# One layer of S5, HGRN, GLA and SSD mixers with an MLP

A Trainium2 kernel in Tile, and a series of changes to it. Each change is traced through the code, then its result is given.

The kernel processes 1032 token columns in two halves of 512 and 520, and its work is written as generators: `main` runs the input projection, output projection and MLP, while `side` and `side2` run the four mixers. A generator that yields `self.need(...)` goes on only when the named marks are in `self.done`. The large products split both operands into F32R high and low parts and add three TensorE products per block into a one-bank PSUM tile. Projections go to the DRAM tiles `PJ`, the mixers load them back, mostly with `get`, and their results are split into `M`, which `outproj` multiplies. Tile supplies the semaphores and gives out the slots of each tag, such as two for `q8` tiles and four for `pm`.

## The inputs

The reference program's inputs, by name, type and shape:

~~~text
x_prompt: float32 [1, 1024, 1024]
x_sample: float32 [8, 1, 1024]
state_s5_re: float32 [1, 8, 16, 64]
state_s5_im: float32 [1, 8, 16, 64]
state_ssd_conv: float32 [1, 8, 3, 512]
state_ssd: float32 [1, 8, 4, 64, 64]
state_hgrn: float32 [1, 8, 4, 64, 64]
state_gla: float32 [1, 8, 4, 32, 64]
norm_mix_g: float32 [1, 1024]
w_in: float32 [1, 1024, 2836]
s5_lam_re: float32 [1, 16, 64]
s5_lam_im: float32 [1, 16, 64]
s5_log_dt: float32 [1, 16]
s5_b_re: float32 [1, 16, 64, 16]
s5_b_im: float32 [1, 16, 64, 16]
s5_c_re: float32 [1, 16, 16, 64]
s5_c_im: float32 [1, 16, 16, 64]
s5_d: float32 [1, 256]
s5_w_glu: float32 [1, 256, 256]
s5_b_glu: float32 [1, 256]
ssd_conv_w: float32 [1, 4, 512]
ssd_conv_b: float32 [1, 512]
ssd_dt_bias: float32 [1, 4]
ssd_a_log: float32 [1, 4]
ssd_d: float32 [1, 4]
ssd_norm_g: float32 [1, 256]
hg_lb_logits: float32 [1, 256]
hg_norm_g: float32 [1, 256]
gla_w_gk2: float32 [1, 16, 128]
gla_b_gk: float32 [1, 128]
gla_norm_g: float32 [1, 64]
w_out: float32 [1, 1024, 1024]
norm_mlp_g: float32 [1, 1024]
w_up: float32 [1, 1024, 4096]
w_down: float32 [1, 4096, 1024]
norm_final_g: float32 [1024]
~~~

## The kernel

This version passes the check below. Parts that the changes do not touch are left out, as marked.

~~~python
import math
from contextlib import ExitStack
import numpy as np
import concourse.bass as bass
import concourse.tile as tile
from concourse import mybir
F32 = mybir.dt.float32
F32R = mybir.dt.float32r
I32 = mybir.dt.int32
AF = mybir.ActivationFunctionType
OP = mybir.AluOpType
T = 1032
TP = 1024
NS = 8
HW = [512, 520]
H0 = [0, 512]
CK = [[(0, 512)], [(0, 260), (260, 520)]]
WM = 520
EPS = 1e-6
MAGIC = 12582912.0
IN_TILES = {
    'u0': 'u', 'u1': 'u',
    'z0': [(256, 384)], 'z1': [(384, 512)],
    'x0': [(512, 640)], 'x1': [(640, 768)], 'x2': [(768, 896)], 'x3': [(896, 1024)],
    'hq0': [(1028, 1156)], 'hq1': [(1156, 1284)],
    'hf0': [(1284, 1412)], 'hf1': [(1412, 1540)],
    'hi0': [(1540, 1668)], 'hi1': [(1668, 1796)],
    'hg0': [(1796, 1924)], 'hg1': [(1924, 2052)],
    'gq0': [(2052, 2180)], 'gk0': [(2180, 2308)],
    'gv0': [(2308, 2436)], 'gv1': [(2436, 2564)],
    'gg0': [(2564, 2692)], 'gg1': [(2692, 2820)],
}
IN_ORDER = ['u0', 'u1', 'hi0', 'hi1', 'hf0', 'hf1', 'hq0', 'hq1', 'gk0', 'gq0', 'gv0', 'gv1',
            'x0', 'x1', 'x2', 'x3', 'hg0', 'hg1', 'gg0', 'gg1', 'z0', 'z1']
S5_PERM = np.arange(256).reshape(8, 2, 16).transpose(1, 2, 0).reshape(256)
def _layout(items):
    d, o = {}, 0
    for n, w in items:
        d[n] = (o, w)
        o += w
    return d, o
PRM, NPRM = _layout([('g1', 8), ('g2', 8), ('gf', 8), ('cw', 16), ('cb', 4), ('dtb', 4), ('alog', 4),
                     ('dsk', 2), ('sng', 2), ('lbl', 2), ('hng', 2), ('bgk', 1), ('gng', 1), ('wgk', 128)])
PS5, NPS5 = _layout([('lre', 8), ('lim', 8), ('ldt', 8), ('bglu', 2), ('Bre', 128), ('Bim', 128), ('Cre', 128),
                     ('Cim', 128), ('sd', 128), ('dsel', 16), ('iota', 128), ('wglu', 512)])
CST, NCST = _layout([('ident', 128), ('tri', 128), ('mneg', 128), ('o1024', 128), ('bo64', 128), ('o256', 128),
# ... lines 47 to 49 left out
    def put(n, v):
        o, w = CST[n]
        c[:, o:o + w] = v
# ... lines 53 to 70 left out
class Prio:
    def __init__(self, tc, off):
        self.tc, self.off = tc, off
    def __enter__(self):
        self.tc.cur_priority += self.off
    def __exit__(self, *a):
        self.tc.cur_priority -= self.off
def width(ap):
    return int(np.prod(ap.shape[1:]))
class Kern:
    def __init__(self, tc, ctx, I, O):
        self.tc, self.nc, self.ctx, self.I, self.O = tc, tc.nc, ctx, I, O
        self.uid = 0
        self.pe = self.lat = self.dlat = 0.0
    def first(self):
        return Prio(self.tc, -1000000)
    def n(self, s):
        self.uid += 1
        return f"{s}_{self.uid}"
    def b(self, shape, name='t'):
        pool, tag, nb = self.here[:3]
        return pool.tile([128] + list(shape), F32, tag='b' + tag, name=self.n(name), bufs=nb)
    def q8(self, shape, name='t'):
        pool, tag = self.here[:2]
        return pool.tile([128] + list(shape), F32, tag='q' + tag, name=self.n(name), bufs=2)
    def sm(self, shape, tag, dt=F32, bufs=1):
        return self.smp.tile([128] + list(shape), dt, tag=tag, name=self.n(tag), bufs=bufs)
    def px(self, name='px'):
        tags = self.here[3]
        tags.append(tags.pop(0))
        return self.ps.tile([128, 512], F32, tag=tags[0], name=self.n(name), bufs=2)
    def pm(self, name='pm'):
        return self.ps.tile([128, 512], F32, tag='pm', name=self.n(name), bufs=4)
    def prm(self, n):
        o, w = PRM[n]
        return self.PR[:, o:o + w]
    def p5(self, n):
        o, w = PS5[n]
        return self.P5[:, o:o + w]
    def cst(self, n):
        o, w = CST[n]
        return self.CS[:, o:o + w]
    def act(self, out, in_, f=AF.Copy, **k):
        self.lat += 250 + width(out) / 1.2
        return self.nc.scalar.activation(out, in_, f, **k)
    def dve(self, out):
        self.lat += 90 + width(out) / 0.96
    def tt(self, out, a, b_, op=OP.mult):
        self.dve(out)
        return self.nc.vector.tensor_tensor(out, a, b_, op)
    def ts(self, out, a, s1, s2=None, op0=OP.mult, op1=None):
        self.dve(out)
        if s2 is None:
            return self.nc.vector.tensor_scalar(out, a, s1, None, op0=op0)
        return self.nc.vector.tensor_scalar(out, a, s1, s2, op0=op0, op1=op1)
    def stt(self, out, a, s, b_, op0, op1):
        self.dve(out)
        return self.nc.vector.scalar_tensor_tensor(out, a, s, b_, op0=op0, op1=op1)
    def cp(self, out, a):
        self.dve(out)
        return self.nc.vector.tensor_copy(out, a)
    def after(self, inst, other):
        self.tc.add_manual_dep(inst.ins, other.ins.name, mybir.DependencyInfo(mybir.DependencyClass.NoSync, mybir.DependencyReason.DATA),
                               reason='order')
    def mm(self, out, l, r, start=True, stop=True, token=None):
        n, m = width(r), width(l)
        if l.dtype == F32R:
            self.pe += n / 2.4
        elif m > 64:
            self.pe += 426 if n < 128 else 1.7 * n
        else:
            self.pe += max(80, 1.05 * n) if m > 32 else max(34, 0.58 * n)
        i = self.nc.tensor.matmul(out, l, r, start=start, stop=stop)
        if token:
            self.tc.stamp_issue_order_token(i.ins, token)
        return i
    def dma(self, out, in_):
        self.dlat = 3200
        return self.nc.sync.dma_start(out, in_)
    def tr(self, out, in_, k=128, base=0):
        self.pe += 109
        o = CST['ident'][0]
        return self.nc.tensor.transpose(out, in_, self.CS[base:base + k, o + base:o + base + k])
    def split(self, hi, lo, x):
        self.act(hi, x)
        self.tt(lo, x, hi.bitcast(F32), OP.subtract)
    def mixed(self, hf, k, x):
        w = HW[hf]
        if 'dbg' in self.O:
            self.dma(self.O['dbg'][k, :, H0[hf]:H0[hf] + w], x[:, :w])
        if self.M[hf] is None:
            self.dma(self.MX[hf][k], x[:, :w])
            self.stored[hf].append(k)
        else:
            self.mix_split(hf, k, x)
    def mix_split(self, hf, k, x):
        M, w = self.M[hf], HW[hf]
        self.split(M[:, k, :w], M[:, 8 + k, :w], x[:, :w])
    def mix_load(self, hf, ks):
        w = HW[hf]
        for k in ks:
            x = self.mp.tile([128, WM], F32, tag='b', name=self.n('mx'), bufs=13)
            self.dma(x[:, :w], self.MX[hf][k])
            self.mix_split(hf, k, x)
    def wprep(self, src, off=-1000000, parts=1, pool=None, pin=False):
        with Prio(self.tc, off):
            pool, nb = (pool, 4) if pool else (self.wp, 2)
            raw = pool.tile([128, 1024], F32, tag='raw', name=self.n('raw'), bufs=2)
            hi = pool.tile([128, 1024], F32R, tag='hi', name=self.n('hi'), bufs=nb)
            lo = pool.tile([128, 1024], F32R, tag='lo', name=self.n('lo'), bufs=nb)
            for c in range(0, 1024, 1024 // parts):
                c = slice(c, c + 1024 // parts)
                d = self.nc.sync.dma_start(raw[:, c], src[:, c])
                if pin:
                    self.tc.keep_in_program_order(d)
                self.split(hi[:, c], lo[:, c], raw[:, c])
        return hi, lo
    def mm3(self, hf, ps, whi, wlo, xhi, xlo, start, stop):
        for a, (w, x) in enumerate(((whi, xhi), (whi, xlo), (wlo, xhi))):
            for p, (c0, c1) in zip(ps, CK[hf]):
                self.mm(p[:, :c1 - c0], w, x[:, c0:c1], start=start and a == 0, stop=stop and a == 2)
    def rstd(self, out, ssq, newton=True):
        self.act(out, ssq, AF.Ln, bias=self.epsb)
        self.act(out, out, AF.Exp, scale=-0.5)
        if newton:
            n = out.shape[-1]
            t = self.sp.tile([128, 512], F32, tag='nw', name=self.n('nw'), bufs=1)[:, :n]
            self.tt(t, out, out)
            self.stt(t, ssq, EPS, t, OP.add, OP.mult)
            self.ts(t, t, -0.5, 1.5, OP.mult, OP.add)
            self.last = self.tt(out, out, t)
# ... lines 202 to 249 left out
    def wait(self):
        return self.lat * 1.5 + self.dlat + 400
    def need(self, hf, *names):
        return lambda: self.done[hf].issuperset(names)
    def setup(self):
        tc, nc, ctx = self.tc, self.nc, self.ctx
        pool = lambda n, **k: ctx.enter_context(tc.tile_pool(name=n, bufs=1, **k))
# ... lines 257 to 259 left out
        self.hp = pool("hp")
        self.dp = pool("dp", space=bass.MemoryType.DRAM)
        self.ps = pool("ps", space=bass.MemoryType.PSUM)
        self.PR = self.cpool.tile([128, NPRM], F32, name='PR')
        self.CS = self.cpool.tile([128, NCST], F32, name='CS')
        self.MK = self.cpool.tile([128, 80], I32, name='MK')
        with Prio(tc, -4000000):
            nc.sync.dma_start(self.PR, self.I['prm'])
            self.wdl = self.cpool.tile([128, 8, 32], F32, name='wdl')
            nc.sync.dma_start(self.wdl, self.I['w_dl'])
            self.tt(self.wdl, self.wdl, self.prm('g1')[:, :, None].to_broadcast([128, 8, 32]))
        self.epsb = self.cpool.tile([128, 1], F32, name='epsb')
        nc.vector.memset(self.epsb, EPS)
        self.PJ = [{n: self.dp.tile([64, 1024] if n in ('u0', 'u1') else [128, w], F32, name=f'pj{n}{h}') for n in IN_ORDER}
                   for h, w in enumerate(HW)]
        self.XD = [[self.dp.tile([128, w], F32, name=f'xd{h}{n}') for n in range(8)] for h, w in enumerate(HW)]
        self.MX = [[self.dp.tile([128, w], F32, name=f'mx{h}{n}') for n in range(8)] for h, w in enumerate(HW)]
        self.PJS = [self.dp.tile([128, NS], F32, name=f'pjs{s}') for s in range(2)]
        self.rpool = None
        self.steps = [None, None]
        self.stored, self.pdl, self.DL, self.dld = [[], []], [None, None], [None, None], [None, None]
        self.X, self.M, self.done = [None, None], [None, None], [set(), set()]
    def slab(self, name):
        return self.hp.tile([128, 16, WM], F32R, tag='H', name=self.n(name), bufs=1)
    def right(self, name):
        if self.rpool is not None:
            self.rpool.close()
        self.rpool = ExitStack()
        return self.rpool.enter_context(self.tc.tile_pool(name=name, bufs=1, reuse_waits='tile', side='right'))
    def slab_right(self, name):
        return self.right(name).tile([128, 16, WM], F32R, name=name)
    def rows(self, name):
        return self.hp.tile([128, WM], F32, tag='R', name=self.n(name), bufs=2)
    def prep_x(self, hf):
        nc, w = self.nc, HW[hf]
        Hs = self.slab('xB') if hf else self.slab_right('xA')
        self.X[hf] = Hs
        for k in range(8):
            if hf:
                x, sq = (self.sp.tile([128, WM], F32, tag='io', name=self.n(n), bufs=4)[:, :w] for n in ('x', 'sq'))
# ... lines 300 to 304 left out
            else:
                if k in (0, 2, 4):
                    self.W0.append(self.wprep(self.I['w_in'][k // 2], 0, 1 if k else 2))
            g = self.prm('g1')[:, k:k + 1]
            self.act(Hs[:, k, :w], x, AF.Copy, scale=g)
            with Prio(self.tc, 0 if hf else 500000):
                self.act(sq, x, AF.Square)
            self.stt(Hs[:, 8 + k, :w], x, g, Hs[:, k, :w].bitcast(F32), OP.mult, OP.subtract)
            if k == 0:
                dl = self.ps.tile([128, 512], F32, tag='py', name=self.n('dl'), bufs=2)
            for j in range(4):
                self.mm(dl[32 * j:32 * j + 32, :128 + (w - 512) * (j == 3)], self.wdl[:, k], x[:, 128 * j:w if j == 3 else 128 * j + 128],
                        k == 0, k == 7)
            self.pdl[hf] = dl
            yield sq
    def spill_dl(self, hf, R):
        w, dl = HW[hf], self.smp.tile([128, 136], F32, name=f'dl{hf}')
        for j in range(4):
            r, c1 = slice(32 * j, 32 * j + 32), w if j == 3 else 128 * j + 128
            self.tt(dl[r, :c1 - 128 * j], self.pdl[hf][r, :c1 - 128 * j], R[r, 128 * j:c1])
        nc = self.nc
        self.DL[hf], self.dld[hf] = dl, self.dp.tile([128, 136], F32, name=f'dld{hf}')
        nc.gpsimd.dma_start(self.dld[hf][:, :128], dl[:, :128])
        if hf:
            nc.gpsimd.dma_start(self.dld[hf][96:112, 128:136], dl[96:112, 128:136])
        self.done[hf].add('dl')
    def sum_rows(self, hf, ps, x, start, stop):
        for p, (c0, c1) in zip(ps, CK[hf]):
            self.mm(p[:, :c1 - c0], self.cst('o1024'), x[:, c0:c1], start, stop)
    def row_factors(self, hf, ps):
        R = self.rows('R')
        for p, (c0, c1) in zip(ps, CK[hf]):
            self.rstd(R[:, c0:c1], p[:, :c1 - c0])
        return R
    def square_factors(self, hf, ssq):
        ps = [self.px() for _ in CK[hf]]
        self.sum_rows(hf, ps, ssq, True, True)
        with self.first():
            return self.row_factors(hf, ps)
    def product(self, hf, wt, Hs):
        hi, lo = wt
        ps = [self.pm() for _ in CK[hf]]
        w = HW[hf]
        for k in range(8):
            s = slice(k * 128, (k + 1) * 128)
            self.mm3(hf, ps, hi[:, s], lo[:, s], Hs[:, k, :w], Hs[:, 8 + k, :w], k == 0, k == 7)
            yield
        return [(p[:, :c1 - c0], c0, c1) for p, (c0, c1) in zip(ps, CK[hf])]
    def inproj(self, hf):
        Hs, pend = self.X[hf], []
        ssq = self.sp.tile([128, WM], F32, tag='ssq', name=self.n('ssq'), bufs=1) if hf == 0 else None
        pr = [self.ps.tile([128, 512], F32, tag='py', name='pr', bufs=2)] if hf == 0 else None
        for i, name in enumerate(IN_ORDER):
            if hf == 0 and 4 <= i < 12:
                with self.first():
                    sq = next(self.px1)
                    if i == 4:
                        self.cp(ssq, sq)
                    else:
                        self.tt(ssq, ssq, sq, OP.add)
            if hf == 0 and i == 16:
                ps = [self.pm() for _ in CK[1]]
                self.sum_rows(1, ps, ssq, True, True)
                with self.first():
                    self.R1 = self.row_factors(1, ps)
                    self.spill_dl(1, self.R1)
            wt = self.W0.pop(0) if self.W0 else self.wprep(self.I['w_in'][i])
            ps = yield from self.product(hf, wt, Hs)
            if i == 1 and hf == 0:
                self.sum_rows(hf, pr, self.sq0, True, True)
                with self.first():
                    self.R0 = self.row_factors(hf, pr)
                    self.R0_ins = self.last
                    self.spill_dl(0, self.R0)
                self.done[0].add('R0')
            pend.append((name, ps))
            if hf or i >= 2:
                for a in pend:
                    with self.first():
                        self.spill(hf, self.R1 if hf else self.R0, *a)
                pend = []
    def spill(self, hf, R, name, ps):
        nc, w = self.nc, HW[hf]
        e = self.sp.tile([128, WM], F32, tag='io', name=self.n('ev'), bufs=4)
        if name in ('u0', 'u1'):
            for p, c0, c1 in ps:
                n1 = min(c1, 512)
                a, nn = c0 // 4, (n1 - c0) // 4
                o = e[:, :512].rearrange("p (j n) -> p n j", j=4)[:, a:a + nn]
# ... lines 394 to 408 left out
        self.done[hf].add(name)
    def get(self, hf, name):
        t = self.b([WM], name)
        self.dma(t[:, :HW[hf]], self.PJ[hf][name])
        return t
    def s5_setup(self):
        nc, P = self.nc, self.p5
        s5 = self.s5p
        self.P5 = s5.tile([128, NPS5], F32, name='P5')
# ... lines 418 to 445 left out
        self.L = L = s5.tile([128, 2, 8, 5], F32, name='Lpow')
# ... lines 447 to 482 left out
        def cmul(ore, oim, a_re, a_im, b_re, b_im, t1, t2, neg_im=False):
            self.tt(t1, a_re, b_re)
            self.tt(t2, a_im, b_im)
            self.tt(ore, t1, t2, OP.subtract)
            self.tt(t1, a_re, b_im)
            self.tt(t2, a_im, b_re)
            if neg_im:
                self.stt(oim, t1, -1.0, t2, OP.mult, OP.subtract)
            else:
                self.tt(oim, t1, t2, OP.add)
# ... lines 493 to 496 left out
        W = self.q8([2, 8, 128], 'W')
        self.Q = s5.tile([128, 2, 8, 128], F32, name='Q')
# ... lines 499 to 532 left out
        self.sn, self.cs = s5.tile([128, 8, 128], F32, name='sn'), s5.tile([128, 8, 128], F32, name='cs')
# ... lines 534 to 538 left out
        self.m4 = s5.tile([128, 8], F32, name='m4')
        self.ts(a4, ar, 4.0)
        self.aexp(self.m4, a4, w)
        self.G = s5.tile([128, 2, 8, 128], F32, name='G')
# ... lines 543 to 559 left out
        Kd = self.dp.tile([2, 16, 8, 7, 16], F32, name='Kd')
# ... lines 561 to 568 left out
        self.TT = s5.tile([128, 8, 128], F32, name='TT')
# ... lines 570 to 576 left out
        self.hc = s5.tile([128, 2, 8], F32, name='hc')
        self.hl = s5.tile([128, 2, 8], F32, name='hl')
        nc.vector.memset(self.hl, 0.0)
        nc.vector.memset(self.hc, 0.0)
    def s5(self, hf):
        nc = self.nc
        ns = 8 * hf
        N = 128 + ns
        yd = self.dp.tile([128, 8, N], F32, name=f'yd{hf}')
        yield self.need(hf, 'u0', 'u1')
        U = self.q8([8, 128 + 2 * ns], 'U')
# ... lines 588 to 596 left out
        Y = self.q8([8, N], 'Y')
# ... lines 598 to 711 left out
    def vtok(self, v):
        V = self.b([4, 128], 'V')
        p = self.px()
        for c in range(4):
            self.tr(p[:, c * 128:(c + 1) * 128], v[:, c * 128:(c + 1) * 128])
        self.act(V, p.rearrange("p (a b) -> p a b", a=4))
        return V
    def srows(self, vs):
        p = self.px()
        for i in range(2):
            self.tr(p[:8, i * 128:(i + 1) * 128], vs[i][:, 512:520])
        s = self.sm([256], 'srow')
        self.act(s[:8], p[:8, :256])
        return s
    def gated(self, hf, nm, q, k, f, vn, Tp, H, sel, state, o_state, p_state, mixi, gn, gates):
        nc = self.nc
        KD = 128 // H
        w = HW[hf]
        vs = [self.get(hf, n) for n in vn]
        S = self.smp.tile([128, Tp, 5, 64], F32, tag=nm + 'S', name=self.n('S'))
# ... lines 732 to 736 left out
        Q = self.q8([Tp, H, 512], 'Q')
        nc.gpsimd.memset(Q, 0.0)
        yield
        V = [self.vtok(v) for v in vs]
        if hf:
            sv = self.dp.tile([8, 256], F32, name=nm + 'sv')
# ... lines 743 to 757 left out
        D = self.b([16, 32], 'D')
        self.tt(D, self.cst('id32')[:, None, :].to_broadcast([128, 16, 32]), dg[:, :16, None].to_broadcast([128, 16, 32]))
        P = self.q8([16, 128], 'P')
        nc.gpsimd.memset(P, 0.0)
        F = [None] * Tp
# ... lines 763 to 801 left out
        if hf:
            po = self.px('pos')
            sts, qbs = [], []
            for t in range(Tp):
# ... lines 806 to 810 left out
                qb = self.smp.tile([128, H, 8], F32, tag=nm + 'qb', name=self.n('qb'), bufs=Tp)
# ... lines 812 to 845 left out
    def levels(self, t, Tp, H, KD, Q, kt, ft, D, P, F):
# ... lines 847 to 850 left out
        for l in range(7):
# ... lines 852 to 888 left out
            nf = self.smp.tile([128, n2], F32, tag=f'F{l}', name=self.n('F'), bufs=2)
            Fv = Ff.rearrange("p (n two) -> p n two", two=2)
            if H == 2:
                for s in range(H):
                    r = slice(s * KD, s * KD + KD)
                    Qv = Q[r, t, s].rearrange("p (n w) -> p n w", w=2 * m)[:, :, m:]
                    self.tt(Qv, Qv, Fv[r, :, 0:1].to_broadcast([KD, n2, m]))
# ... lines 896 to 904 left out
    def hgrn_setup(self):
        lb, t = self.sm([2], 'lb'), self.sm([2], 'lbt')
        lg = self.prm('lbl')
        self.tt(t, lg, lg, OP.subtract)
        self.act(t, t, AF.Exp)
        self.nc.vector.reciprocal(lb, t)
        self.tt(t, t, lb)
        self.tt(lb, t, t, OP.subtract)
        self.lbf, self.ol = self.sm([2], 'lbf'), self.sm([2], 'lbo')
        self.ts(self.lbf, lb, 1e-30, None, OP.max)
        self.ts(self.ol, lb, -1.0, 1.0, OP.mult, OP.add)
    def hgrn(self, hf):
        yield self.need(hf, 'hf0', 'hf1', 'hq0', 'hq1', 'hi0', 'hi1')
        q, k, f = [], [], []
        w = HW[hf]
        for i in range(2):
            z = self.get(hf, f'hf{i}')
            sp, sn = self.b([WM], 'sp'), self.b([WM], 'sn')
            self.act(sp[:, :w], z[:, :w], AF.Sigmoid)
            self.act(sn[:, :w], z[:, :w], AF.Sigmoid, scale=-1.0)
            self.stt(sp[:, :w], sn[:, :w], self.lbf[:, i:i + 1], sp[:, :w], OP.mult, OP.add)
            self.ts(sn[:, :w], sn[:, :w], self.ol[:, i:i + 1])
            f.append(sp)
            k.append(sn)
        q = [self.get(hf, f'hq{i}') for i in range(2)]
        yield from self.gated(hf, 'hg', q, k, f, ['hi0', 'hi1'], 2, 2, self.cst('sel2'), self.I['st_hg'], self.O['s_hg'], self.O['p_hg'],
                   4, [self.prm('hng')[:, i:i + 1] for i in range(2)], ['hg0', 'hg1'])
    def gla(self, hf):
        w = HW[hf]
        yield self.need(hf, 'dl', 'gq0', 'gk0', 'gv0', 'gv1')
        dl, d = self.b([WM], 'dl'), self.dld[hf]
        self.dma(dl[:16, :512].rearrange("p (j n) -> p j n", j=4), bass.AP(tensor=d.tensor, offset=d.offset, ap=[[136, 16], [4352, 4], [1, 128]]))
        if hf:
            self.dma(dl[:16, 512:520], d[96:112, 128:136])
        yield
        al, t1 = self.b([WM], 'al'), self.b([WM], 'gt')
        bg = self.prm('bgk')
        for c0, c1 in CK[hf]:
            p = self.px()
            self.mm(p[:, :c1 - c0], self.prm('wgk')[:16], dl[:16, c0:c1])
            self.act(t1[:, c0:c1], p[:, :c1 - c0], AF.Abs, bias=bg)
            self.ts(al[:, c0:c1], p[:, :c1 - c0], bg, 0.0, OP.add, OP.min)
        self.act(t1[:, :w], t1[:, :w], AF.Exp, scale=-1.0)
        self.act(t1[:, :w], t1[:, :w], AF.Ln, bias=1.0)
        self.tt(al[:, :w], al[:, :w], t1[:, :w], OP.subtract)
        self.act(al[:, :w], al[:, :w], AF.Exp, scale=1.0 / 16)
        q = self.get(hf, 'gq0')
        self.ts(q[:, :w], q[:, :w], 32.0 ** -0.5)
        k = self.get(hf, 'gk0')
        yield from self.gated(hf, 'gl', [q], [k], [al], ['gv0', 'gv1'], 1, 4, self.cst('sel4'), self.I['st_gl'], self.O['s_gl'],
                   self.O['p_gl'], 6, [self.prm('gng')] * 2, ['gg0', 'gg1'])
    def ssd_setup(self):
        self.halo = self.smp.tile([128, 4, 3], F32, tag='halo', name='halo')
        self.nc.vector.memset(self.halo, 0.0)
        self.da = self.smp.tile([128, 4], F32, tag='da', name='da')
        self.aexp(self.da, self.prm('alog'), 4)
    def ssd_steps(self, hf):
        nc = self.nc
        yield self.need(hf, 'dl')
        dl = self.DL[hf]
        p = self.px()
        self.tr(p[:, :128], dl[:, :128])
        W = 20
        g = lambda n: self.sm([W], 'dt' + n)
        x = g('x')
        nc.vector.memset(x, 0.0)
        dtb = self.prm('dtb')
        self.tt(x[:, :16].rearrange("p (c h) -> p c h", h=4), p[:, :128].rearrange("p (c m) -> p c m", m=32)[:, :, 16:20],
                dtb[:, None, :].to_broadcast([128, 4, 4]), OP.add)
        if hf:
            self.tr(p[:8, 128:160], dl[96:128, 128:136], 32, 96)
            self.tt(x[:8, 16:], p[:8, 144:148], dtb[:8], OP.add)
        nx, e, d, s, s2, y, dt_ = (g(c) for c in 'nedsqyt')
        self.ts(nx, x, -1.0)
        self.tt(nx, nx, x, OP.min)
        self.aexp(e, nx, W)
        self.ts(d, e, 2.0, None, OP.add)
        nc.vector.reciprocal(d, d)
        self.tt(s, e, d)
        self.tt(s2, s, s)
        self.ts(y, s2, 2.0 / 15, 2.0 / 13, OP.mult, OP.add)
        for j in (11, 9, 7, 5, 3, 1):
            self.tt(y, y, s2)
            self.ts(y, y, 2.0 / j, None, OP.add)
        self.tt(y, y, s)
        self.stt(dt_, x, 0.0, y, OP.max, OP.add)
        la = g('l')
        v = lambda t: t.rearrange("p (c h) -> p c h", h=4)
        self.stt(v(la), v(dt_), -1.0, self.da[:, None, :].to_broadcast([128, 5, 4]), OP.mult, OP.mult)
        yield
        p = self.px()
        self.mm(p[:, 0:16], self.cst('tri'), la[:, :16])
        self.mm(p[:, 64:80], self.cst('ones'), la[:, :16])
        cum, tot, wt = g('c'), g('o'), g('w')
        self.cp(cum[:, :16], p[:, 0:16])
        self.cp(tot[:, :16], p[:, 64:80])
        self.tt(wt[:, :16], tot[:, :16], cum[:, :16], OP.subtract)
        self.act(wt[:, :16], wt[:, :16], AF.Exp)
        dec = self.sm([4, 2], 'dec')
        tv = tot[:, :16].rearrange("p (c g s) -> p c g s", g=2, s=2)
        for g_ in range(2):
            r = slice(64 * g_, 64 * g_ + 64)
            self.act(dec[r], tv[r, :, g_], AF.Exp)
        yield
        p = self.px()
        self.tr(p[:16, :128], cum[:, :16])
        cr = self.sm([128], 'cr')
        self.cp(cr[:16], p[:16, :128])
        cd = self.dp.tile([16, 128], F32, name=f'cd{hf}')
        self.dma(cd, cr[:16])
        self.steps[hf] = dt_, la, cum, wt, dec, cd
        self.done[hf].add('steps')
    def ssd(self, hf):
# ... lines 1018 to 1045 left out
        X, B, C = xa[:2], xa[2], xa[3]
        dt_, la, cum, wt, dec, cd = self.steps[hf]
        E = self.q8([16, 128], 'E')
# ... lines 1049 to 1061 left out
        S = self.smp.tile([128, 5, 2, 64], F32, tag='ssS', name=self.n('S'))
# ... lines 1063 to 1102 left out
        for g_ in range(2):
            pa, pi = self.px('pa'), self.px('pi')
            for c in range(4):
                for s_ in range(2):
                    h = 2 * g_ + s_
                    self.mm(pa[64 * s_:64 * s_ + 64, c * 128:(c + 1) * 128], V[:, c, h * 64:h * 64 + 64], E[:, c * 4 + h])
            r = slice(64 * g_, 64 * g_ + 64)
            for c in range(4):
                self.mm(pi[:, c * 128:(c + 1) * 128], S[r, c].rearrange("p s v -> p (s v)"), C[r, c * 128:(c + 1) * 128])
# ... lines 1112 to 1114 left out
        if hf:
# ... lines 1116 to 1120 left out
            sd = self.dp.tile([8, 256], F32, name='ssdv')
            dd = self.dp.tile([8, 4], F32, name='ssdd')
# ... lines 1123 to 1125 left out
            for g_ in range(2):
                self.dma(db[64 * g_:64 * g_ + 64], bass.AP(tensor=dd.tensor, offset=dd.offset + g_ * 2, ap=[[0, 64], [4, 8], [1, 2]]))
            pos = self.px('pos')
            cb = self.sm([2, 8], 'scb')
            nc.vector.memset(cb, 0.0)
            for g_ in range(2):
                r = slice(64 * g_, 64 * g_ + 64)
                self.cp(cb[r, g_], C[r, 512:520])
            for s_ in range(2):
                st, vb = self.b([8, 64], 'sst'), self.b([8, 64], 'svb')
                self.dma(st, self.I['st_ssd'][:, s_])
                for g_ in range(2):
                    self.dma(vb[64 * g_:64 * g_ + 64], bass.AP(tensor=sd.tensor, offset=sd.offset + (2 * g_ + s_) * 64,
                                                               ap=[[0, 64], [256, 8], [1, 64]]))
                self.tt(st, st, db[:, :, s_:s_ + 1].to_broadcast([128, 8, 64]))
                self.tt(vb, vb, B[:, 512:520, None].to_broadcast([128, 8, 64]))
# ... lines 1142 to 1145 left out
                for b_ in range(8):
                    self.mm(out[:, :, b_], st[:, b_], cb[:, :, b_])
            for g_ in range(2):
                self.act(y[g_][:, 512:520], pos[:, g_ * 8:g_ * 8 + 8])
        sq = []
        yield self.need(hf, 'z0', 'z1')
        for g_ in range(2):
            z = self.get(hf, f'z{g_}')
            self.stt(y[g_][:, :w], X[g_][:, :w], self.prm('dsk')[:, g_:g_ + 1], y[g_][:, :w], OP.mult, OP.add)
            self.tt(y[g_][:, :w], y[g_][:, :w], z[:, :w])
            q = self.b([WM], 'ysq')
            self.act(q[:, :w], y[g_][:, :w], AF.Square)
            sq.append(q)
        yield
        rs = self.b([WM], 'yrs')
        for c0, c1 in CK[hf]:
            p = self.px()
            for g_ in range(2):
                self.mm(p[:, :c1 - c0], self.cst('o256'), sq[g_][:, c0:c1], g_ == 0, g_ == 1)
            self.rstd(rs[:, c0:c1], p[:, :c1 - c0], newton=False)
        for g_ in range(2):
            self.stt(y[g_][:, :w], y[g_][:, :w], self.prm('sng')[:, g_:g_ + 1], rs[:, :w], OP.mult, OP.mult)
            self.mixed(hf, 2 + g_, y[g_])
    def sumsq(self, hf, x, n, ssq):
        w = HW[hf]
        if n == 0:
            self.act(ssq[:, :w], x, AF.Square)
        else:
            sq = self.sp.tile([128, WM], F32, tag='io', name=self.n('sq'), bufs=4)
            self.act(sq[:, :w], x, AF.Square)
            self.tt(ssq[:, :w], ssq[:, :w], sq[:, :w], OP.add)
    def outproj(self, hf):
        nc, w = self.nc, HW[hf]
        H2 = self.slab('h2')
        ssq = self.sp.tile([128, WM], F32, tag='ssq', name=self.n('ssq'), bufs=1)
        for n in range(8):
            wt = self.wprep(self.I['w_out'][n])
            x = self.sp.tile([128, WM], F32, tag='io', name=self.n('x2'), bufs=4)[:, :w]
            nc.sync.dma_start(x, self.I['xT'][n, :, H0[hf]:H0[hf] + w])
            ps = yield from self.product(hf, wt, self.M[hf])
            with self.first():
                for p, c0, c1 in ps:
                    self.tt(x[:, c0:c1], p, x[:, c0:c1], OP.add)
                g = self.prm('g2')[:, n:n + 1]
                self.act(H2[:, n, :w], x, AF.Copy, scale=g)
                self.stt(H2[:, 8 + n, :w], x, g, H2[:, n, :w].bitcast(F32), OP.mult, OP.subtract)
                self.sumsq(hf, x, n, ssq)
                nc.gpsimd.dma_start(self.XD[hf][n], x)
        return H2, ssq
    def mlp(self, hf, H2, ssq):
        nc, w = self.nc, HW[hf]
        X2 = self.fp.tile([128, 8, WM], F32, tag='X2', name=self.n('X2'), bufs=1)
        for n in range(8):
            nc.sync.dma_start(X2[:, n, :w], self.XD[hf][n])
        R = None
        for fb in range(8):
            A = []
            for f in range(4):
                wt = self.wprep(self.I['w_up'][fb * 4 + f])
                a = self.fp.tile([128, 2, WM], F32R, tag='a', name=self.n('a'), bufs=4)
                ps = yield from self.product(hf, wt, H2)
                if R is None:
                    R = self.square_factors(hf, ssq)
                with self.first():
                    for p, c0, c1 in ps:
                        r = self.sp.tile([128, WM], F32, tag='io', name=self.n('r'), bufs=4)[:, :c1 - c0]
# ... lines 1212 to 1218 left out
            for q in range(4):
                hi, lo = self.wprep(self.I['w_dn'][fb, q])
                pp = [[self.pm() if n2 == 0 or not hf else self.px() for _ in CK[hf]] for n2 in range(2)]
                for n2, f0, f1 in ((0, 0, 3), (1, 0, 3), (0, 3, 4), (1, 3, 4)) if q == 0 else ((0, 0, 4), (1, 0, 4)):
                    for f in range(f0, f1):
                        s = slice(n2 * 512 + f * 128, n2 * 512 + f * 128 + 128)
                        self.mm3(hf, pp[n2], hi[:, s], lo[:, s], A[f][:, 0, :w], A[f][:, 1, :w], f == 0, f == 3)
                        yield
                    if f1 == 4:
# ... lines 1228 to 1231 left out
        ssq = self.sp.tile([128, WM], F32, tag='ssq', name=self.n('ssq'), bufs=1)
# ... lines 1233 to 1237 left out
        R = self.square_factors(hf, ssq)
# ... lines 1239 to 1242 left out
    def close(self, A, X2, ssq):
        nc = self.nc
        W = [self.wprep(self.I['w_dn'][7, q], pool=self.late, pin=True) for q in range(4)]
        for c0, c1 in CK[1]:
            for n in range(8):
                hi, lo = W[n // 2]
                p = self.pm()[:, :c1 - c0]
                for f in range(4):
                    s = slice(n % 2 * 512 + f * 128, n % 2 * 512 + f * 128 + 128)
                    for a, (wt, i) in enumerate(((hi, 0), (hi, 1), (lo, 0))):
                        self.mm(p, wt[:, s], A[f][:, i, c0:c1], f == 0 and a == 0, f == 3 and a == 2)
                yield
                x = X2[:, n, c0:c1]
                sq = ssq[:, c0:c1] if n == 0 else self.sp.tile([128, WM], F32, tag='io', name=self.n('sq'), bufs=4)[:, c0:c1]
                with self.first():
                    self.tt(x, p, x, OP.add)
                    self.act(sq, x, AF.Square)
                    if 0 < n < 7:
                        self.tt(ssq[:, c0:c1], ssq[:, c0:c1], sq, OP.add)
                    self.act(x, x, AF.Copy, scale=self.prm('gf')[:, n:n + 1])
            p = self.px()[:, :c1 - c0]
            self.mm(p, self.cst('o1024'), ssq[:, c0:c1], True, False)
            self.mm(p, self.cst('o1024'), sq, False, True)
            with self.first():
                R = self.rows('R')[:, c0:c1]
# ... lines 1268 to 1272 left out
    def main(self):
        yield from self.inproj(0)
        self.yp = self.right('yp')
        self.done[0].add('yp')
        yield from self.inproj(1)
        yield self.need(0, 'mix')
        a = yield from self.outproj(0)
        self.fp = self.right('fp')
        yield from self.mlp(0, *a)
        yield self.need(1, 'mix')
        self.tc.keep_in_program_order(self.nc.scalar.preload_act_table_set('natural_log_exp_and_others'))
        a = yield from self.outproj(1)
        self.mid.close()
        self.late = self.ctx.enter_context(self.tc.tile_pool(name="late", bufs=1, reuse_waits='tile'))
        yield from self.mlp(1, *a)
    def side(self):
        yield from self.s5_setup()
        self.hgrn_setup()
        self.ssd_setup()
        yield from self.s5(0)
        yield from self.hgrn(0)
        yield from self.ssd(0)
        self.done[0].add('ssd')
        yield from self.s5(1)
        self.s5p_close()
        mb = self.mid.enter_context(self.tc.tile_pool(name="mb", bufs=1, reuse_waits='tile'))
        self.M[1] = mb.tile([128, 16, WM], F32R, name='mixB')
        self.mix_load(1, self.stored[1])
        self.here[3][:] = ['px', 'py']
        yield [self.hgrn(1), self.ssd_steps(1)]
        yield from self.gla(1)
        yield from self.ssd(1)
        self.done[1].add('mix')
    def side2(self):
        yield self.need(0, 'yp')
        self.here[0] = self.yp
        yield from self.ssd_steps(0)
        yield from self.gla(0)
        self.M[0] = self.slab_right('mixA')
        self.mix_load(0, self.stored[0])
        yield self.need(0, 'ssd')
        self.done[0].add('mix')
    def run(self):
        tc = self.tc
        self.setup()
        es = self.ctx
        self.smp = es.enter_context(tc.tile_pool(name="smp", bufs=1))
        self.carry = {n: self.smp.tile([128, t, 64], F32, tag='ca' + n, name='ca' + n) for n, t in (('hg', 2), ('gl', 1), ('ss', 2))}
        self.mid = mid = ExitStack()
        self.mp = mid.enter_context(tc.tile_pool(name="mp", bufs=1))
        e5 = ExitStack()
        self.s5p = e5.enter_context(tc.tile_pool(name="s5p", bufs=1))
# ... lines 1325 to 1337 left out
OUTS = {
# ... lines 1339 to 1342 left out
def lay_in(d):
    f = np.float32
    A = lambda n: np.asarray(d[n])
# ... lines 1346 to 1350 left out
    tiles = []
    for n in IN_ORDER:
        rs = IN_TILES[n]
        if rs == 'u':
# ... lines 1355 to 1368 left out
    ch = lambda v, k: v.reshape(k, 128).T
    pr = np.zeros((128, NPRM), f)
    def put(n, v):
        o, wd = PRM[n]
        pr[:, o:o + wd] = v
    put('g1', ch(A('norm_mix_g')[0], 8))
    put('g2', ch(A('norm_mlp_g')[0], 8))
# ... lines 1376 to 1380 left out
    put('dsk', ch(np.repeat(A('ssd_d')[0], 64), 2))
    put('sng', ch(A('ssd_norm_g')[0], 2))
    put('lbl', ch(A('hg_lb_logits')[0], 2))
    put('hng', ch(A('hg_norm_g')[0], 2))
    put('bgk', ch(A('gla_b_gk')[0], 1))
    put('gng', np.tile(A('gla_norm_g')[0], 2)[:, None])
    pr[:16, PRM['wgk'][0]:PRM['wgk'][0] + 128] = A('gla_w_gk2')[0]
    out['prm'] = pr
    p5 = np.zeros((128, NPS5), f)
    def put5(n, v):
        o, wd = PS5[n]
        p5[:, o:o + wd] = v
    gp = lambda v: v.reshape((8, 2, 64) + v.shape[2:]).transpose((1, 2, 0) + tuple(range(3, v.ndim + 1))).reshape(128, -1)
# ... lines 1394 to 1407 left out
    out['ps5'] = p5
    s5 = lambda v: v[0].reshape(8, 8, 2, 64).transpose(2, 3, 1, 0).reshape(128, 8, 8)
    out['st_s5'] = c(np.stack([s5(A('state_s5_re')), s5(A('state_s5_im'))]))
    out['st_cv'] = c(A('state_ssd_conv')[0].reshape(8, 3, 4, 128).transpose(3, 2, 0, 1))
    out['st_ssd'] = c(A('state_ssd')[0].reshape(8, 2, 2, 64, 64).transpose(1, 3, 2, 0, 4).reshape(128, 2, 8, 64))
# ... lines 1413 to 1415 left out
def lay_out(r):
    c = np.ascontiguousarray
    y = np.asarray(r['y']).reshape(1024, T).T
    s5 = lambda v: v.reshape(2, 64, 8).transpose(2, 0, 1).reshape(1, 1, 16, 64)
    s5s = lambda v: v.reshape(2, 64, 8, 8).transpose(3, 2, 0, 1).reshape(1, 8, 16, 64)
    p, s = np.asarray(r['p_s5']), np.asarray(r['s_s5'])
    outs = (
        y[:TP].reshape(1, TP, 1024), y[TP:].reshape(NS, 1, 1024),
        s5(p[:, 0]), s5(p[:, 1]),
        np.asarray(r['p_cv']).transpose(2, 1, 0).reshape(1, 1, 3, 512),
        np.asarray(r['p_ssd']).reshape(2, 64, 2, 64).transpose(0, 2, 1, 3).reshape(1, 1, 4, 64, 64),
# ... lines 1427 to 1435 left out
def build(tc, I, O):
    with ExitStack() as ctx:
        Kern(tc, ctx, I, O).run()
def kernel(**inputs):
    import concourse.bacc as _bacc
    from concourse.bass_utils import run_bass_kernel_spmd as _run
    nc = _bacc.Bacc("TRN2", target_bir_lowering=False, num_devices=1)
    arrays = {f"in_{k}_dram": v for k, v in lay_in(inputs).items()}
    I = {k[3:-5]: nc.dram_tensor(k, v.shape, mybir.dt.from_np(v.dtype), kind="ExternalInput").ap() for k, v in arrays.items()}
    O = {k: nc.dram_tensor(f"out_{k}_dram", s, F32, kind="ExternalOutput").ap() for k, s in OUTS.items()}
    with tile.TileContext(nc, schedule_with_timeline_sim=True) as tc:
        build(tc, I, O)
    r = _run(nc, [arrays], core_ids=[0])
    return lay_out({k: r.results[0][f"out_{k}_dram"] for k in OUTS})
~~~

## The check

Each version is built for the chip and then run in the instruction-level simulator with its race detector on. The run must end, and the outputs must be finite and agree with the reference within bounds. A version can fail by a data race (a PSUM bank conflict among them), a semaphore race, a deadlock, NaN or inf, wrong values, a read of memory that it has not written, or a refusal by the build. The simulator fills memory that was never written with NaN and refuses most reads of bytes that still belong to an earlier tile. Tile gives a tile its slot at its first write; tiles of one tag take their slots in the order in which the code first writes them, while other ready work may be reordered; a deadlock over slots is found when the kernel is built.

## Change 1, to the kernel above

~~~diff
--- before.py
+++ after.py
@@ -324,9 +324,7 @@
             self.tt(dl[r, :c1 - 128 * j], self.pdl[hf][r, :c1 - 128 * j], R[r, 128 * j:c1])
         nc = self.nc
         self.DL[hf], self.dld[hf] = dl, self.dp.tile([128, 136], F32, name=f'dld{hf}')
-        nc.gpsimd.dma_start(self.dld[hf][:, :128], dl[:, :128])
-        if hf:
-            nc.gpsimd.dma_start(self.dld[hf][96:112, 128:136], dl[96:112, 128:136])
+        nc.gpsimd.dma_start(self.dld[hf][:, :w - 384], dl[:, :w - 384])
         self.done[hf].add('dl')
     def sum_rows(self, hf, ps, x, start, stop):
         for p, (c0, c1) in zip(ps, CK[hf]):
~~~

The change replaces the two stores in `spill_dl`, one of columns 0 to 127 and one for the second half's last 8 columns of rows 96 to 111, with one store of `dl[:, :w - 384]` on all 128 rows. Two things are to be checked: whether every element of `dl` that the store reads has been written, and whether `gla` finds in `dld` the same elements at the same offsets.

`spill_dl` fills `dl`, a `[128, 136]` tile, with four `self.tt` calls, one per band of 32 rows. Bands 0 to 2 have `c1` equal to `128 * j + 128`, so each writes columns 0 to 127. Band 3 has `c1` equal to `w`, so it writes `w - 384` columns: 128 in half 0 and 136 in half 1. In half 0 the store reads 128 columns, and all of them are written. In half 1 it reads 136 columns of all 128 rows, but columns 128 to 135 of rows 0 to 95 have no writer. That is 96 × 8 = 768 unwritten elements, and the store in `spill_dl(1, self.R1)` reads them.

In DRAM the row pitch stays 136. `gla` reads `[[136, 16], [4352, 4], [1, 128]]`, which is columns 0 to 127 of rows 32j to 32j + 15, and `d[96:112, 128:136]`. Those elements land at the same offsets, so the second place holds. A chip would only carry unused bytes along; what breaks is the simulator's rule on unwritten memory.

Verdict: it reads memory that it has not written, or goes out of bounds.

Result: the version read memory that it had not written, or went out of bounds.

~~~text
RuntimeError: Attempt to read data for sbuf tensor dl1_1331 (id: 205) accessed memory that's partially uninitialized
~~~

## Change 2, to the kernel above

~~~diff
--- before.py
+++ after.py
@@ -341,13 +341,13 @@
         self.sum_rows(hf, ps, ssq, True, True)
         with self.first():
             return self.row_factors(hf, ps)
-    def product(self, hf, wt, Hs):
+    def product(self, hf, wt, Hs, ks=range(8)):
         hi, lo = wt
         ps = [self.pm() for _ in CK[hf]]
         w = HW[hf]
-        for k in range(8):
+        for k in ks:
             s = slice(k * 128, (k + 1) * 128)
-            self.mm3(hf, ps, hi[:, s], lo[:, s], Hs[:, k, :w], Hs[:, 8 + k, :w], k == 0, k == 7)
+            self.mm3(hf, ps, hi[:, s], lo[:, s], Hs[:, k, :w], Hs[:, 8 + k, :w], k == ks[0], k == ks[-1])
             yield
         return [(p[:, :c1 - c0], c0, c1) for p, (c0, c1) in zip(ps, CK[hf])]
     def inproj(self, hf):
@@ -1182,7 +1182,7 @@
             wt = self.wprep(self.I['w_out'][n])
             x = self.sp.tile([128, WM], F32, tag='io', name=self.n('x2'), bufs=4)[:, :w]
             nc.sync.dma_start(x, self.I['xT'][n, :, H0[hf]:H0[hf] + w])
-            ps = yield from self.product(hf, wt, self.M[hf])
+            ps = yield from self.product(hf, wt, self.M[hf], (0, 1, 4, 5, 6, 7, 2, 3))
             with self.first():
                 for p, c0, c1 in ps:
                     self.tt(x[:, c0:c1], p, x[:, c0:c1], OP.add)
~~~

The change gives `product` an order `ks` for its contraction blocks, natural by default, and `outproj` passes an order that puts blocks 2 and 3 last. Two things are to be checked: whether in each accumulation group `start` falls on the first matmul issued and `stop` on the last, and whether `hi`, `lo` and `Hs` are indexed by the same block `k` at every step.

`mm3` passes `start=start and a == 0` and `stop=stop and a == 2`, so each tile in `ps` gets `start` once, in its first of three products at the block where `product` says so. With `(0, 1, 4, 5, 6, 7, 2, 3)`, `ks[0]` is 0 and is visited first, and `ks[-1]` is 3 and is visited last. A group is 8 × 3 = 24 matmuls: the first clears, the other 23 accumulate, and `stop` falls on the 24th. The two chunks of half 1 sit in two `pm` tiles of 2 KiB per partition, one bank each, so neither clears the other. `inproj` and `mlp` pass no `ks`; `range(8)` gives 0 and 7 as before.

Inside the loop `s` is `slice(k * 128, (k + 1) * 128)` for both `hi` and `lo`, and the moving operands are `Hs[:, k, :w]` and `Hs[:, 8 + k, :w]`. `mix_split` stores block `k` at those same two indices. Every block meets its own weights once, and the sum differs only in the order of its additions.

Verdict: it passes the check.

Result: the version passed the check.

## Change 3, to the kernel above

~~~diff
--- before.py
+++ after.py
@@ -277,7 +277,7 @@
         self.PJS = [self.dp.tile([128, NS], F32, name=f'pjs{s}') for s in range(2)]
         self.rpool = None
         self.steps = [None, None]
-        self.stored, self.pdl, self.DL, self.dld = [[], []], [None, None], [None, None], [None, None]
+        self.stored, self.pdl, self.DL = [[], []], [None, None], [None, None]
         self.X, self.M, self.done = [None, None], [None, None], [set(), set()]
     def slab(self, name):
         return self.hp.tile([128, 16, WM], F32R, tag='H', name=self.n(name), bufs=1)
@@ -320,13 +320,9 @@
     def spill_dl(self, hf, R):
         w, dl = HW[hf], self.smp.tile([128, 136], F32, name=f'dl{hf}')
         for j in range(4):
-            r, c1 = slice(32 * j, 32 * j + 32), w if j == 3 else 128 * j + 128
+            r, c1 = slice(32 * j, 32 * j + 32), HW[hf] if j == 3 else 128 * j + 128
             self.tt(dl[r, :c1 - 128 * j], self.pdl[hf][r, :c1 - 128 * j], R[r, 128 * j:c1])
-        nc = self.nc
-        self.DL[hf], self.dld[hf] = dl, self.dp.tile([128, 136], F32, name=f'dld{hf}')
-        nc.gpsimd.dma_start(self.dld[hf][:, :128], dl[:, :128])
-        if hf:
-            nc.gpsimd.dma_start(self.dld[hf][96:112, 128:136], dl[96:112, 128:136])
+        self.DL[hf] = dl
         self.done[hf].add('dl')
     def sum_rows(self, hf, ps, x, start, stop):
         for p, (c0, c1) in zip(ps, CK[hf]):
@@ -932,16 +928,15 @@
     def gla(self, hf):
         w = HW[hf]
         yield self.need(hf, 'dl', 'gq0', 'gk0', 'gv0', 'gv1')
-        dl, d = self.b([WM], 'dl'), self.dld[hf]
-        self.dma(dl[:16, :512].rearrange("p (j n) -> p j n", j=4), bass.AP(tensor=d.tensor, offset=d.offset, ap=[[136, 16], [4352, 4], [1, 128]]))
-        if hf:
-            self.dma(dl[:16, 512:520], d[96:112, 128:136])
-        yield
+        dl = self.DL[hf]
         al, t1 = self.b([WM], 'al'), self.b([WM], 'gt')
         bg = self.prm('bgk')
-        for c0, c1 in CK[hf]:
+        for j0, j1 in ((0, 4),) if hf == 0 else ((0, 2), (2, 4)):
             p = self.px()
-            self.mm(p[:, :c1 - c0], self.prm('wgk')[:16], dl[:16, c0:c1])
+            c0, c1 = j0 * 128, w if j1 == 4 else j1 * 128
+            for j in range(j0, j1):
+                r, a = slice(32 * j, 32 * j + 16), j * 128
+                self.mm(p[:, a - c0:min(a - c0 + 136, c1 - c0) if j == 3 else a - c0 + 128], self.prm('wgk')[r], dl[r, :128 + (c1 - 512 if j == 3 else 0)])
             self.act(t1[:, c0:c1], p[:, :c1 - c0], AF.Abs, bias=bg)
             self.ts(al[:, c0:c1], p[:, :c1 - c0], bg, 0.0, OP.add, OP.min)
         self.act(t1[:, :w], t1[:, :w], AF.Exp, scale=-1.0)
@@ -1384,7 +1379,8 @@
     put('hng', ch(A('hg_norm_g')[0], 2))
     put('bgk', ch(A('gla_b_gk')[0], 1))
     put('gng', np.tile(A('gla_norm_g')[0], 2)[:, None])
-    pr[:16, PRM['wgk'][0]:PRM['wgk'][0] + 128] = A('gla_w_gk2')[0]
+    for j in range(4):
+        pr[32 * j:32 * j + 16, PRM['wgk'][0]:PRM['wgk'][0] + 128] = A('gla_w_gk2')[0]
     out['prm'] = pr
     p5 = np.zeros((128, NPS5), f)
     def put5(n, v):
~~~

The change removes the DRAM copy `dld`, replicates `wgk` at partitions 0, 32, 64 and 96, and has `gla` multiply 16-row slices of `DL[hf]` in place. Two things are to be checked: whether matmuls with operands at those four start partitions may write neighbouring columns of one `px` bank, and whether their column ranges fill exactly the part of `p` read over `c0:c1`.

`p` is a `[128, 512]` F32 tile, 2 KiB per partition, which is one PSUM bank. In half 0 the loop `for j in range(j0, j1):` issues four matmuls into it. Their operands `self.prm('wgk')[r]` and `dl[r, ...]` start at partitions 0, 32, 64 and 96 with 16 rows, so they are four different row tiles. `wgk` has 128 columns, so each matmul writes all 128 partitions.

The Trainium skill's page on TensorE says that matmuls on different row groups run concurrently, about 4 ns apart. Its PSUM page says that writes from different row tiles of one tiling mode into one bank and quadrant collide unless software orders them. Between j = 0, writing columns 0 to 127, and j = 1, writing 128 to 255, stands no reader and no wait, only PE program order. Disjoint columns do not help inside one bank.

The column ranges are right: 4 × 128 = 512 in half 0, then 256 and 128 + 136 = 264 in half 1. The race is in `gla(0)`, and at 128 columns a chip raises the collision error as well.

Verdict: it fails with a data race.

Result: the version failed with a data race.

~~~text
PsumBankConflict: PSUM bank conflict (core 0): PE WRITE(px_334_1947) and the earlier PE WRITE(px_334_1947) both use PSUM bank 1, partitions 0-31, and nothing orders them: the earlier instruction is PE instruction #888 and engine PE is only synchronized with PE instructions through #882. PSUM collision: two Tensor Engine matmuls from different row tiles (stationary operands at SBUF partitions 0 and 32, tiling mode 32x128) write the same PSUM bank quadrant (partitions 0-127 and 0-127) without ordering. The PE array runs different row tiles of one tiling mode concurrently; on trn2 this is NRT error 1004 (PSUM_COLLISION) at 4 or more fp32 columns per matmul and silently wrong sums at 1-2 columns. Order the two with a semaphore wait, or put them on different banks. (neuron-cc's scheduler fences such pairs, in a pass concourse does not run; Tile serializes the accesses to each PSUM bank.)
[cut]
~~~

## Change 4, to the kernel above

~~~diff
--- before.py
+++ after.py
@@ -29,8 +29,9 @@
     'gq0': [(2052, 2180)], 'gk0': [(2180, 2308)],
     'gv0': [(2308, 2436)], 'gv1': [(2436, 2564)],
     'gg0': [(2564, 2692)], 'gg1': [(2692, 2820)],
+    'dl': [(2820, 2836), 16, (1024, 1028), 92],
 }
-IN_ORDER = ['u0', 'u1', 'hi0', 'hi1', 'hf0', 'hf1', 'hq0', 'hq1', 'gk0', 'gq0', 'gv0', 'gv1',
+IN_ORDER = ['u0', 'u1', 'hi0', 'hi1', 'hf0', 'hf1', 'hq0', 'hq1', 'dl', 'gk0', 'gq0', 'gv0', 'gv1',
             'x0', 'x1', 'x2', 'x3', 'hg0', 'hg1', 'gg0', 'gg1', 'z0', 'z1']
 S5_PERM = np.arange(256).reshape(8, 2, 16).transpose(1, 2, 0).reshape(256)
 def _layout(items):
@@ -932,10 +933,7 @@
     def gla(self, hf):
         w = HW[hf]
         yield self.need(hf, 'dl', 'gq0', 'gk0', 'gv0', 'gv1')
-        dl, d = self.b([WM], 'dl'), self.dld[hf]
-        self.dma(dl[:16, :512].rearrange("p (j n) -> p j n", j=4), bass.AP(tensor=d.tensor, offset=d.offset, ap=[[136, 16], [4352, 4], [1, 128]]))
-        if hf:
-            self.dma(dl[:16, 512:520], d[96:112, 128:136])
+        dl = self.get(hf, 'dl')
         yield
         al, t1 = self.b([WM], 'al'), self.b([WM], 'gt')
         bg = self.prm('bgk')
@@ -961,9 +959,11 @@
     def ssd_steps(self, hf):
         nc = self.nc
         yield self.need(hf, 'dl')
-        dl = self.DL[hf]
+        dl = self.get(hf, 'dl')
+        yield
         p = self.px()
-        self.tr(p[:, :128], dl[:, :128])
+        for c in range(4):
+            self.tr(p[:, c * 4:c * 4 + 4], dl[32:36, c * 128:(c + 1) * 128], 4, 32)
         W = 20
         g = lambda n: self.sm([W], 'dt' + n)
         x = g('x')
~~~

The change adds a projection tile `'dl'` to `IN_TILES` and `IN_ORDER`, loads it through `get` in `gla` and `ssd_steps`, and transposes rows 32 to 35 into 4-column groups of `p`. Two things are to be checked: whether `PJ[hf]['dl']` is stored before `'dl'` in `done` admits its readers, and whether the columns of `p` read into `x` are those the transposes write.

`spill_dl` still runs `self.done[hf].add('dl')`, for half 0 at `i == 1` of `inproj(0)`, while the new tile is index 8 of `IN_ORDER`. Half 0 is safe all the same: `side2` begins with `yield self.need(0, 'yp')`, and `main` adds `'yp'` after all of `inproj(0)`. For half 1 the mark comes at `i == 16` of `inproj(0)`, before `inproj(1)` starts, so it does not guard the load in `ssd_steps(1)`. That fault comes second: `side` reaches `ssd_steps(1)` after `ssd(0)`, which unpacks the `self.steps[hf]` that `ssd_steps(0)` sets.

In `ssd_steps(0)` the four transposes write `p[:, c * 4:c * 4 + 4]`, columns 0 to 15 of a new `px` tile. The `self.tt` into `x[:, :16]` still splits `p[:, :128]` by `m=32` and takes `[:, :, 16:20]`: columns 16 to 19, 48 to 51, 80 to 83 and 112 to 115. None of these 16 columns was written for this tile. The read meets bytes left by an earlier tile of the bank, and a chip would compute the steps from them.

Verdict: it reads memory that it has not written, or goes out of bounds.

Result: the version read memory that it had not written, or went out of bounds.

~~~text
RuntimeError: Attempt to read data for psum tensor px_303_1799 (id: 50) accessed memory that's potentially conflicting with
  - dl_6_192 (line 315, 
~~~
